# A change to a kernel

A Trainium2 kernel in raw Bass. Each change is traced through the code before it is run; then its result is given, and at the end why.

## The inputs

From the reference program:

~~~python
D_MODEL = 1024
BATCH = 1
SEQ = 256
DEPTH = 2
HEAD_DIM = 64
A_HEADS = 8
A_KV_HEADS = 2
B_GROUPS = ((128, 1), (512, 4), (2048, 16))
B_HEADS_PER_GROUP = 4
B_HEADS = len(B_GROUPS) * B_HEADS_PER_GROUP
GRID_W = 64
ROPE_THETA = 10000.0
Q_BLOCK = 128
N_EXPERTS = 16
N_GROUPS = 4
EXPERTS_PER_GROUP = N_EXPERTS // N_GROUPS
TOP_K = 2
D_EXPERT = 256
LN_EPS = 1e-5
RMS_EPS = 1e-6
DN_ALPHA = (2.0 * DEPTH) ** 0.25
DN_BETA = (8.0 * DEPTH) ** -0.25
A_Q = A_HEADS * HEAD_DIM
A_KV = A_KV_HEADS * HEAD_DIM
B_W = B_HEADS * HEAD_DIM
B_OUT = B_HEADS_PER_GROUP * HEAD_DIM
N_IN = A_Q + 2 * A_KV + 3 * B_W + 2 * D_MODEL
IN_SPLITS = (A_Q, A_Q + A_KV, A_Q + 2 * A_KV, A_Q + 2 * A_KV + B_W,
             A_Q + 2 * A_KV + 2 * B_W, A_Q + 2 * A_KV + 3 * B_W)
N_MEM = 256
N_BRANCH = 4
BRANCH_WIDTH = D_MODEL // N_BRANCH
IN_WIDTH = 9 * BRANCH_WIDTH
RET_HEADS = BRANCH_WIDTH // HEAD_DIM
RET_CHUNK = 128
POOL_WINDOWS = (2, 4, 8, 16)
POOL_GROUPS = len(POOL_WINDOWS)
def setup_inputs(seed=0):
    out = dict(first_inputs(seed))
    for name, value in second_inputs(seed + 1).items():
        if name != "x":
            out[name + "_2"] = value
    return out
def setup_inputs(seed=0):
    import zlib
    import numpy as np
    out = dict(_drawn_inputs(seed))
    spreads = {}
    factors = {'b_ada': 2.77,
     'q_norm_g': 8.0,
     'k_norm_g': 8.0,
     'norm_mem_g_2': 8.0,
     'ret_norm_g_2': 6.711,
     'pool_scale_2': 4.303,
     'na_q_norm_g_2': 8.0,
     'na_k_norm_g_2': 8.0,
     'na_rpb_2': 64.0,
     'mem_q_norm_g_2': 8.0,
     'mem_k_norm_g_2': 8.0,
     'norm_ffn_g_2': 2.978}
    for name, (base, spread) in spreads.items():
        noise = np.random.default_rng([zlib.crc32(name.encode()), seed]).standard_normal(out[name].shape)
        drawn = base * np.exp(spread * noise) if base else spread * noise
        out[name] = __import__('jax').numpy.asarray(drawn.astype(out[name].dtype))
    for name, factor in factors.items():
        out[name] = (out[name] * factor).astype(out[name].dtype)
    return out
~~~

## The kernel

This version passes the check below. Parts that the changes do not touch are left out, as marked.

~~~python
import math
from collections import deque
from contextlib import ExitStack
import numpy as np
import concourse.bass as bass
from concourse import mybir
F32 = mybir.dt.float32
F32R = mybir.dt.float32r
ALU = mybir.AluOpType
ACT = mybir.ActivationFunctionType
AX = mybir.AxisListType
P = 128
D = 1024
S = 256
HD = 64
L = 2
NE = 16
FF = 2816
ALPHA = (2.0 * L) ** 0.25
LN_EPS = 1e-5
# ... lines 21 to 24 left out
COLS = {}
# ... lines 26 to 37 left out
N_CONS = _spans(CONS, [("ident", 128), ("cos1", 64), ("sin1", 64), ("cos2", 64), ("sin2", 64),
# ... lines 39 to 42 left out
    cons = np.zeros((P, N_CONS), f)
    def put(name, a):
        cons[:, CONS[name][0]:CONS[name][1]] = a
# ... lines 46 to 49 left out
    row, col = (t // 64).astype(f), (t % 64).astype(f)
# ... lines 51 to 69 left out
        lo, hi = np.clip(t - w // 2, 0, S), np.clip(t + w // 2, 0, S)
# ... lines 71 to 77 left out
class Queues:
# ... lines 79 to 83 left out
    def wait(self, eng, deps):
        for d in deps:
# ... lines 86 to 91 left out
            if self.seen[eng].get(s, 0) < v:
                self.seen[eng][s] = v
                self.q[eng].append(("wait", s, v))
    def mark(self, label):
        self.marks.append((label, {e: sum(1 for i in q if i[0] == "op") for e, q in self.q.items()}))
    def op(self, eng, fn, *deps, sig=True):
        self.wait(eng, deps)
        if sig:
            self.n[eng] = self.n.get(eng, 0) + 1
        self.q[eng].append(("op", fn, (eng, 1) if sig else None))
        return (eng, self.n.get(eng, 0))
    def dma(self, eng, sem, out, src, *deps):
        self.wait(eng, deps)
        self.n[sem] = self.n.get(sem, 0) + 16
        self.q[eng].append(("op", lambda e: e.dma_start(out, src), (sem, 16)))
        return (sem, self.n[sem])
def plan(nc, T, dr, units, real):
    Q = Queues()
    op, dma = Q.op, Q.dma
# ... lines 111 to 147 left out
    def unit(src, a, b, split=True):
        i = st["use"]
        st["use"] += 1
        if not real:
            units.append((src, a, b, split))
            return (i, None, None, None)
        pump()
        if split:
            j = spl_no[i] % NSPL
            hi = T["whi"][j][:, 0:a * b].rearrange("p (a b) -> p a b", a=a)
            lo = T["wlo"][j][:, 0:a * b].rearrange("p (a b) -> p a b", a=a)
            return (i, hi, lo, prepared[i])
        raw = T["raw"][i % NRAW][:, 0:a * b].rearrange("p (a b) -> p a b", a=a)
        return (i, raw, None, landed[i])
    def done(u, tok):
        i = u[0]
        if real:
            if units[i][3]:
                held[spl_no[i]] = tok
            else:
                released[i] = tok
            pump()
    if not real:
        full = op
        def op(eng, fn, *deps, sig=True):
            return None
        def dma(*a):
            return None
    ring = deque((b, None) for b in range(8))
    def take():
        b, free = ring.popleft()
        return b, T["ps"][b], free
    def put(b, tok):
        ring.append((b, tok))
    def col(name, j=0, n=1):
        a = COLS[name][0] + j
        return T["cols"][:, a:a + n]
# ... lines 185 to 192 left out
    def small(n):
        if small_at[0] + n > T["small"].shape[1]:
            small_at[0] = 0
        a = small_at[0]
        small_at[0] += n
        return T["small"][:, a:a + n]
    H = (T["Hh"], T["Hl"])
    B = (T["Bh"], T["Bl"])
    x, T1, T2, G, AR = T["x"], T["T1"], T["T2"], T["G"], T["AR"]
# ... lines 202 to 204 left out
    def mm(out, lhsT, rhs, start, stop, *deps, sig=False):
        return op("pe", lambda e: e.matmul(out, lhsT, rhs, start=start, stop=stop), *deps, sig=sig)
    def mm3(out, lhsT, rhs, start, stop, *deps, sig=False):
        (lh, ll), (rh, rl) = lhsT, rhs
        mm(out, lh, rh, start, False, *deps)
        mm(out, lh, rl, False, False)
        return mm(out, ll, rh, False, stop, sig=sig)
    def tr(out, src, *deps, sig=False):
        return op("pe", lambda e: e.transpose(out, src, ident), *deps, sig=sig)
    def act(out, src, func, *deps, **k):
        return op("act", lambda e: e.activation(out, src, func, **k), *deps)
    def tt(out, a, b, o, *deps, eng="dve"):
        return op(eng, lambda e: e.tensor_tensor(out, a, b, o), *deps)
    def ts(out, a, s1, s2, o0, o1, *deps, eng="dve"):
        if o1 is None:
            return op(eng, lambda e: e.tensor_scalar(out, a, s1, None, o0), *deps)
        return op(eng, lambda e: e.tensor_scalar(out, a, s1, s2, o0, o1), *deps)
    def stt(out, a, s, b, o0, o1, *deps):
        return op("dve", lambda e: e.scalar_tensor_tensor(out=out, in0=a, scalar=s, in1=b, op0=o0, op1=o1), *deps)
# ... lines 224 to 229 left out
    def split(hi, lo, src, *deps):
        t1 = act(hi, src, ACT.Copy, *deps)
        t2 = tt(lo, src, hi.bitcast(F32), ALU.subtract, t1, *deps)
        return [t1, t2]
    def rsqrt(ap, n, scale, eps, *deps):
        t = ts(ap, ap, scale, eps, ALU.mult, ALU.add, *deps)
        return op("pool", lambda e: e.tensor_tensor(ap, ap, T["mhalf"][:, 0:n], ALU.pow), t, tok["mhalf"])
    def proj_T(u, rhs, n_k, blk0, out, *deps, k0=0):
        last = None
        for j in range(2):
            for k in range(n_k):
                c = (blk0 + j) * P
                last = mm3(out[:, j * S:(j + 1) * S],
                           (u[1][:, k, c:c + P], u[2][:, k, c:c + P]) if real else (0, 0),
                           (rhs[0][:, k0 + k, :], rhs[1][:, k0 + k, :]), k == 0, k == n_k - 1,
                           u[3], *deps, sig=(j == 1 and k == n_k - 1))
        return last
    def proj_tok256(u, lhs, out, *deps):
        last = None
# ... lines 249 to 255 left out
    def w_unit8(w, c0, n=256):
        return w[:, c0:c0 + n].rearrange("(k p) c -> p k c", p=P)
    def tok_proj(w, c0, lhs, *deps):
        u = unit(w_unit8(w, c0), 8, S)
        b, ps, free = take()
        t = proj_tok256(u, lhs, ps, free, *deps)
        done(u, t)
        return b, ps, t
    def T_proj(w, c0, rhs, *deps):
        u = unit(w_unit8(w, c0), 8, S)
        b, ps, free = take()
# ... lines 267 to 291 stand in the diff
    tok["rows"] = dma("act", "s_rows", T["rows"][:, :], dr["rows"].partition_broadcast(P))
    csil = T["csil"]
# ... lines 294 to 315 stand in the diff
        b, ps, free = take()
        m = mod_cols(l, part)
        t = op("pe", lambda e, o=ps[0:8, 0:P]: e.transpose(o, m, ident), mod_tok[(l, part)], free, tok["cons"])
        t = copy(T["crow"][0:8, 0:P], ps[0:8, 0:P], t)
        put(b, t)
        toks = []
        for h in range(2):
            b, ps, free = take()
            last = None
            for j in range(4):
                kk = 4 * h + j
# ... lines 327 to 332 left out
    def ln(src, dst, *deps):
        sb = small(12)
        for h in range(2):
            t = op("dve", lambda e, h=h: e.bn_stats(sb[:, 6 * h:6 * h + 6], src[:, 512 * h:512 * h + 512]), *deps)
        mv = small(2)
        t = op("dve", lambda e: e.bn_aggr(mv, sb), t)
        t = rsqrt(mv[:, 1:2], 1, 1.0, LN_EPS, t)
        return ts(dst, src, mv[:, 0:1], mv[:, 1:2], ALU.subtract, ALU.mult, t)
    def rms(src, dst, junk, *deps):
        ss = small(1)
# ... lines 343 to 374 stand in the diff
        ss = small(n)
        t = red(ss, tmp, ALU.add, t0)
        t = rsqrt(ss, n, 1.0 / HD, RMS_EPS, t)
        t_src = tt(dst, src, ss.unsqueeze(2).broadcast_to([P, n, HD]), ALU.mult, t, *deps)
# ... lines 379 to 388 left out
    def head_softmax(Sb, n, qscale, toks_in, src=None, *deps):
# ... lines 390 to 394 left out
        es = [act(Sb[:, i, :], frm[:, i, :], ACT.Exp, t, bias=mx[:, i:i + 1], scale=qscale,
# ... lines 396 to 414 left out
    def pv(h, n_g, PT, v, toks, dst_blk, v_tok):
# ... lines 416 to 418 left out
        b, ps, free = pair["b"]
        last = None
# ... lines 421 to 426 left out
        res = last
# ... lines 428 to 433 left out
    free_B = [None]
    B_tok = {}
    def pipeline(heads, filler, per=1):
        n = len(heads)
        for i in range(n + 2):
            if i < n:
                heads[i][0]()
            for _ in range(per):
                next(filler, None)
            if 0 <= i - 2 < n:
                heads[i - 2][2]()
            if 0 <= i - 1 < n:
# ... lines 446 to 457 stand in the diff
                for c in range(2):
                    for f in range(2):
                        a = (i % 4) * 2 + f
                        last = mm3(acc[2 * t + c][1][:, :],
                                   (B[0][:, a, t * P:(t + 1) * P], B[1][:, a, t * P:(t + 1) * P]),
                                   (u[1][:, f, c * 512:(c + 1) * 512], u[2][:, f, c * 512:(c + 1) * 512])
                                   if real else (0, 0),
                                   i == 0 and f == 0, i == n - 1 and f == 1, u[3], act_done[i],
                                   acc[2 * t + c][2], sig=(f == 1))
                    if i == n - 1:
# ... lines 468 to 506 stand in the diff
        kd3 = kd.rearrange("p (b s) -> p b s", s=S)
        vd = arena(3072, 1536).rearrange("p (t c) -> p t c", t=2)
        PT = arena(4608, 1536)
        qaT = arena(6144, 1024).rearrange("p (j s) -> p j s", j=4)
        kaT = arena(7168, 256)
        va = arena(7424, 256).rearrange("p (t c) -> p t c", t=2)
# ... lines 513 to 519 stand in the diff
            dst = qa[:, t, :].rearrange("p (h d) -> p h d", d=HD)
            gq = row("qn", 64 * l, 64).unsqueeze(1).broadcast_to([P, 8, HD])
            tc_ = copy(qa[:, t, :].rearrange("p (j a d) -> p j a d", a=2, j=4),
                       bs[t][1][:, :].rearrange("p (a j d) -> p j a d", a=2, j=4), ts_[t], fa)
            put(bs[t][0], tc_)
            tq, _ = head_rms(dst, dst, gq, tmp, 8, tc_, h_toks)
# ... lines 526 to 531 left out
        b, ps, t_p = tok_proj(w, 512, H, h_toks)
# ... lines 533 to 538 left out
        tk, _ = head_rms(kav, kav, gk, T2[:, 0:256].rearrange("p (h d) -> p h d", d=HD), 4, t1, h_toks)
        for t in range(2):
# ... lines 541 to 545 left out
            tk = rotate(v[:, :, :, 0], v[:, :, :, 1], v[:, :, :, 0], v[:, :, :, 1], c, s, t4, tk)
        t_vd, t_qd, t_kd = [], [], []
        for i in range(3):
            b, ps, t_p = tok_proj(w, 2304 + S * i, H)
            e = copy(vd[:, :, S * i:S * i + S], ps[:, :].rearrange("p (t c) -> p t c", t=2), t_p, fa,
# ... lines 551 to 562 stand in the diff
            b, ps, free = take()
            last = None
            for j in range(2):
# ... lines 566 to 572 left out
        b, ps, free = take()
# ... lines 574 to 578 left out
        g_tok = []
        def gates():
            for i in range(8):
                b, ps, t_p = T_proj(w, 3072 + S * i, H)
                e = copy(G3[:, 2 * i:2 * i + 2, :], ps[:, :].rearrange("p (b s) -> p b s", b=2), t_p, free_G[0],
                         eng="dve" if i % 2 else "act")
# ... lines 585 to 590 stand in the diff
        t_al = tok["alibi"]
        al = T["TB"][:, 0:1536].rearrange("p (t g s) -> p t g s", t=2, g=3)
        bufs = [T1[:, 0:1536], T2[:, 0:1536]]
        state = {}
        pt_free = [[fa, t_qa]]
        al_used = []
        def dilated(j, i):
            Sb = bufs[i % 2].rearrange("p (t n) -> p t n", t=2)
            def s1():
                toks = []
# ... lines 601 to 625 left out
        pipeline([dilated(j, j) for j in range(4)], gates(), per=2)
        free_TB[0] = al_used
        def globl(h, i):
# ... lines 629 to 640 left out
            def s2():
                state[("t", i)], state[i] = probs_T(Sb, 1, pt, state[("p", i)], pt_free[0])
            def s3():
# ... lines 644 to 671 stand in the diff
        for m in range(4):
# ... lines 673 to 679 stand in the diff
        m_toks = []
        for uu in range(2):
            u = unit(dr["w_pa"][l][:, uu * 512:uu * 512 + 512].rearrange("(k p) c -> p k c", p=P), 4, 512)
            for mm_ in range(2):
                m = 2 * uu + mm_
                b, ps, free = take()
# ... lines 686 to 706 stand in the diff
        x_toks = residual_ln(ys, G[:, 0:1024], G[:, 1024:2048], G[:, 2048:3072], gb, lg, lb,
                             lambda t: T1[:, 1024 * t:1024 * t + 1024], [state[11], state[10], state[9], state[8]])
# ... lines 709 to 728 stand in the diff
                             lambda t: G[:, 1024 * t:1024 * t + 1024], [y])
        free_G[0] = x_toks
# ... lines 731 to 740 stand in the diff
        out = []
        for t in range(2):
            v = tmp(t)
            es = []
            for c in range(2):
                b, ps, ty = ys[t][c]
                e = tt(v[:, 512 * c:512 * c + 512], ps[:, :], gate[:, 512 * c:512 * c + 512], ALU.mult, ty,
                       g_tok, deps)
# ... lines 749 to 760 stand in the diff
        for t in range(2):
            for k in range(8):
                last = mm(ps[:, 16 * t:16 * t + 16], Hf[:, k, t * P:(t + 1) * P],
                          col("router", 16 * k, 16), k == 0, k == 7, h_toks, free, sig=(t == 1 and k == 7))
        R = T["R"]
# ... lines 766 to 771 stand in the diff
        e_sc = e
        e = tt(sel.rearrange("p (t e) -> p t e", t=2), sc.rearrange("p (t e) -> p t e", t=2), rb, ALU.add, e,
               tok["rows"])
        s4 = sel.rearrange("p (g e) -> p g e", e=4)
        rank, cmp_ = r(64, 32), r(96, 32)
# ... lines 777 to 781 left out
        for a in range(4):
            for b_ in range(a + 1, 4):
                sa, sb = s4[:, :, a:a + 1], s4[:, :, b_:b_ + 1]
# ... lines 785 to 806 left out
        e = tt(rank, rank, sc, ALU.mult, e)
        tot = r(192, 2)
        e = red(tot, rank.rearrange("p (t e) -> p t e", t=2), ALU.add, e)
# ... lines 810 to 821 stand in the diff
            for j in range(2):
                k = 2 * m + j
                last = mm(ps[:, j * S:(j + 1) * S], ident[0:16, k:k + 1].broadcast_to([16, P]),
                          T["crow"][0:16, :], True, True, e, free, sig=(j == 1))
            c = copy(G[:, 512 * m:512 * m + 512], ps[:, :], last, free_G[0], eng="act" if m % 2 else "dve")
# ... lines 827 to 832 stand in the diff
        src = row("dec", 0, 16)
        e = ts(z, src, -1.0, None, ALU.mult, None, tok["rows"])
        e = tt(a, z, src, ALU.min, e)
        e = act(u, a, ACT.Exp, e)
        e1 = ts(w, u, 1.0, None, ALU.add, None, e)
# ... lines 838 to 847 left out
    def to_T(src, dst, toks, *deps):
        b, ps, free = take()
        last = None
        for blk in range(2):
            for t in range(2):
                last = tr(ps[:, blk * S + t * P:blk * S + t * P + P], src[:, t, blk * P:(blk + 1) * P], toks, free,
                          sig=(blk == 1 and t == 1))
# ... lines 855 to 859 left out
    def second_layer(l, x_toks, t_gam):
        w = dr["w_in2"][l]
        xn = T1[:, :].rearrange("p (t d) -> p t d", t=2)
        def t2(a):
            return arena(a * 512, 512)
        fa = free_AR[0]
# ... lines 866 to 868 left out
        for i, n in enumerate(names):
            tiles[n] = t2(i)
        def v3(n):
# ... lines 872 to 892 stand in the diff
                              vh(T1[:, 512:1024]), 8, t_in, fa, h2, hr_last[0])
            hr_last[0] = ts_
            return t, ts_
        Q.mark(f"B{l} proj")
        t_mk, t_s = hr(pk[:, :], "mk", "mk", tk)
# ... lines 898 to 910 stand in the diff
                c = con("cos2")[:, 32 * t:32 * t + 32].unsqueeze(1).broadcast_to([P, 4, 32])
                s = con("sin2")[:, 32 * t:32 * t + 32].unsqueeze(1).broadcast_to([P, 4, 32])
                v = v3(name)[:, t, :].rearrange("p (h two i) -> p h two i", two=2, i=32)
# ... lines 914 to 916 left out
        b, ps, t_p = tok_proj(w, 2 * S, H)
        t_rv = copy(tiles["rv"], ps[:, :], t_p, fa, eng="dve")
        put(b, t_rv)
        ud = unit(dr["decay_m"].rearrange("p (a s) -> p a s", s=512), 2, 512, split=False)
# ... lines 921 to 930 left out
        b, ps, t_p = tok_proj(w, 4 * S, H)
# ... lines 932 to 971 left out
        b, ps, t_p = tok_proj(w, 7 * S, H)
# ... lines 973 to 995 left out
        b, ps, free = take()
        last = None
# ... lines 998 to 1006 left out
        b, ps, free = take()
# ... lines 1008 to 1013 left out
        es = []
# ... lines 1015 to 1020 left out
        b, ps, t = to_T(r3, None, t_r)
# ... lines 1022 to 1028 left out
        bias = T["TB"][:, :].rearrange("p (a s) -> p a s", s=S)
        t_bias = tt(bias, bias, con("mask").unsqueeze(1).broadcast_to([P, 8, S]), ALU.add, t_nab)
        b_used = []
        state = {}
        G3 = G[:, :].rearrange("p (b s) -> p b s", s=S)
        g_tok = {}
# ... lines 1035 to 1087 left out
        free_AR[0] = pt_free[0]
# ... lines 1089 to 1094 left out
        m_toks = []
        s_done = [state[7], state[6], state[5], state[4]]
        prev = {}
        for z, n in enumerate(order):
# ... lines 1099 to 1104 left out
            for m in range(4):
# ... lines 1106 to 1108 left out
                tv_ = T1[:, 512 * m:512 * m + 512]
# ... lines 1110 to 1112 left out
                else:
                    e = tt(gv, gv, ps[:, :], ALU.mult, last, g_tok[n])
                    put(b, e)
                    e = tt(tv_, tv_, gv, ALU.add, e, prev[m], eng="pool" if m % 2 else "dve")
# ... lines 1117 to 1124 stand in the diff
        free_B[0] = last
        B_tok.clear()
        Q.mark(f"B{l} wout")
# ... lines 1128 to 1134 stand in the diff
                put(bs[t][0], e)
                xs[t].append(e)
# ... lines 1137 to 1149 stand in the diff
        for t in range(2):
            for c in range(2):
                xv = x[:, t, 512 * c:512 * c + 512]
                b, ps, _ = acc[2 * t + c]
                e = tt(xv, xv, ps[:, :], ALU.add, y[2 * t + c])
                put(b, e)
                out[t].append(e)
# ... lines 1157 to 1164 stand in the diff
        xt = first_layer(l, xt)
    for l in range(L):
        xt = second_layer(l, xt, t_gam)
# ... lines 1168 to 1170 left out
    Q.wait("sp", [("s_out", 32)])
    return Q
def build(nc, dr):
    ctx = ExitStack()
    with ctx:
        def sb(name, shape, dt=F32):
            return ctx.enter_context(nc.sbuf_tensor(name, shape, dt))
        T = {
            "raw": [sb(f"raw{i}", [P, 2048]) for i in range(NRAW)],
            "whi": [sb(f"whi{i}", [P, 2048], F32R) for i in range(NSPL)],
            "wlo": [sb(f"wlo{i}", [P, 2048], F32R) for i in range(NSPL)],
# ... lines 1182 to 1191 stand in the diff
        plan(nc, T, dr, units, False)
        Q = plan(nc, T, dr, units, True)
        sems = {}
# ... lines 1195 to 1206 left out
        def _(e):
            emit("sp", e)
        @block.gpsimd
        def _(e):
# ... lines 1211 to 1227 left out
    router = a["w_router"].reshape(8, P, NE).transpose(1, 0, 2).reshape(P, -1)
    cols = np.concatenate([columns(a["c"]), columns(a["b_ada"]), columns(a["norm_mix_g_2"]),
                           columns(a["norm_mem_g_2"]), columns(a["norm_ffn_g_2"]), columns(a["pool_scale_2"]),
                           router, pw], 1)
# ... lines 1232 to 1249 left out
    feed, dr = {}, {}
# ... lines 1251 to 1253 left out
        dr[k] = nc.dram_tensor("in_" + k, v.shape, F32, kind="ExternalInput").ap()
# ... lines 1255 to 1258 left out
~~~

## The check

Each version is built for the chip and then run in the instruction-level simulator with its race detector on. The run must end, and the outputs must be finite and agree with the reference within bounds. A version can fail by a data race, a semaphore race, a deadlock, NaN or inf, wrong values, a read of memory that it has not written, or a refusal by the build. The simulator fills memory that was never written with NaN and refuses most reads of bytes that still belong to an earlier tile. The race detector takes semaphore waits and drains, with what follows from them, as order. Queue order serves between TensorE's matmuls and transposes, except in the row-tile case below; on another engine it does not order a compute instruction's write after an earlier compute instruction's read, whatever the distance. It also counts as data races, when nothing orders them, two engines on one PSUM bank and 32-partition quadrant, reads included; two matmuls from different row tiles of one tiling mode into one bank and quadrant; and two Pool instructions in which different Q7 cores both read or both write the same 16 partitions, the cores being counted from each operand's start partition. A wait on an engine's compute instruction covers its earlier compute instructions. Most reads of SBUF or PSUM bytes last written under another tensor's name are refused, padding included.

## Change 1, to the kernel above

~~~diff
--- before.py
+++ after.py
@@ -267,25 +267,41 @@
         t = proj_T(u, rhs, 8, 0, ps, free, *deps)
         done(u, t)
         return b, ps, t
-    def tok_proj512(w, rhs_cols, n_kt, lhs, *deps):
+    def tok_proj512(w, rhs_cols, n_kt, lhs, dep, *deps):
         bs = [take() for _ in range(2)]
-        last = None
-        n_u = n_kt // 4
-        for a in range(n_u):
-            u = unit(w[a * 512:(a + 1) * 512, rhs_cols:rhs_cols + 512].rearrange("(k p) c -> p k c", p=P), 4, 512)
-            toks = []
-            for t in range(2):
+        us = [unit(w[a * 512:(a + 1) * 512, rhs_cols:rhs_cols + 512].rearrange("(k p) c -> p k c", p=P), 4, 512)
+              for a in range(n_kt // 4)]
+        toks = []
+        for t in range(2):
+            for a, u in enumerate(us):
                 for k in range(4):
                     kk = 4 * a + k
                     last = mm3(bs[t][1][:, :],
                                (lhs[0][:, kk, t * P:(t + 1) * P], lhs[1][:, kk, t * P:(t + 1) * P]),
                                (u[1][:, k, :], u[2][:, k, :]) if real else (0, 0),
-                               kk == 0, kk == n_kt - 1, u[3], bs[t][2], *deps, sig=(k == 3))
-                toks.append(last)
-            done(u, last)
+                               kk == 0, kk == n_kt - 1, u[3], bs[t][2], dep(t, kk), *deps, sig=(k == 3))
+                if t == 1:
+                    done(u, last)
+            toks.append(last)
         return bs, toks
+    def tok_proj_two(w, cs, lhs, dep):
+        us = [unit(w_unit8(w, c), 8, S) for c in cs]
+        bs = [take() for _ in cs]
+        res = []
+        for t in range(2):
+            for u, (b, ps, free) in zip(us, bs):
+                for k in range(8):
+                    last = mm3(ps[:, t * S:(t + 1) * S],
+                               (lhs[0][:, k, t * P:(t + 1) * P], lhs[1][:, k, t * P:(t + 1) * P]),
+                               (u[1][:, k, :], u[2][:, k, :]) if real else (0, 0), k == 0, k == 7,
+                               u[3], dep(t, k), free, sig=(k == 7))
+                if t == 1:
+                    done(u, last)
+                    res.append((b, ps, last))
+        return res
     tok = {}
     tok["mhalf"] = op("pool", lambda e: e.memset(T["mhalf"][:, :], -0.5))
+    tok["ones"] = op("pool", lambda e: e.memset(T["ones"][:, :], 1.0))
     tok["cons"] = dma("act", "s_cons", T["cons"][:, :], dr["cons"])
     tok["cols"] = dma("act", "s_cols", T["cols"][:, :], dr["cols"])
     tok["x"] = dma("act", "s_x", x[:, :, :], dr["x"].rearrange("(t p) d -> p t d", p=P))
@@ -294,22 +310,53 @@
     t_c = act(csil[:, :], col("c", 0, 8), ACT.Silu, tok["cols"])
     modT = T["modT"]
     mod_tok = {}
-    def mod_part(l, part):
-        b, ps, free = take()
-        last = None
-        for a in range(4):
-            u = unit(w_unit8(dr["w_ada"][l], part * D + a * S), 8, S, split=False)
-            for j in range(2):
-                for k in range(8):
-                    last = mm(ps[:, 2 * a + j:2 * a + j + 1], u[1][:, k, j * P:(j + 1) * P] if real else 0,
-                              csil[:, k:k + 1], k == 0, k == 7, u[3], t_c, free, sig=(j == 1 and k == 7))
-            done(u, last)
-        m = modT[:, 48 * l + 8 * part:48 * l + 8 * part + 8]
-        t = tt(m, ps[:, 0:8], col("b_ada", 48 * l + 8 * part, 8), ALU.add, last, tok["cols"])
-        put(b, t)
-        if part in (1, 4):
-            t = ts(m, m, 1.0, None, ALU.add, None, t)
-        mod_tok[(l, part)] = t
+    mod_list = [(0, 1), (0, 0), (0, 2), (0, 4), (0, 3), (0, 5), (1, 1), (1, 0), (1, 2), (1, 4), (1, 3), (1, 5)]
+    mod_work = deque((l, part, h, a) for l, part in mod_list for h in range(2) for a in range(2))
+    mod_acc = [AR[:, 7936 + 512 * i:8448 + 512 * i] for i in range(2)]
+    mod_free = [None, None]
+    mod_pend = []
+    def mod_final():
+        while mod_pend:
+            l, part, h, acc, e = mod_pend.pop(0)
+            b, ps, free = take()
+            for j in range(4):
+                last = mm(ps[:, j:j + 1], acc[:, j * P:(j + 1) * P], T["ones"][:, 0:1], True, True, e, free,
+                          tok["ones"], sig=(j == 3))
+            mod_free[h] = last
+            a = 48 * l + 8 * part + 4 * h
+            t = tt(modT[:, a:a + 4], ps[:, 0:4], col("b_ada", a, 4), ALU.add, last, tok["cols"])
+            put(b, t)
+            if part in (1, 4):
+                t = ts(modT[:, a:a + 4], modT[:, a:a + 4], 1.0, None, ALU.add, None, t)
+            mod_tok.setdefault((l, part), []).append(t)
+    def mod_step(n=1):
+        for _ in range(n):
+            if not mod_work:
+                mod_final()
+                return
+            l, part, h, a = mod_work.popleft()
+            c0 = part * D + h * 512
+            u = unit(dr["w_ada"][l][a * 512:(a + 1) * 512, c0:c0 + 512].rearrange("(k p) c -> p k c", p=P), 4, 512,
+                     split=False)
+            acc = mod_acc[h]
+            e = mod_run.get(h)
+            for k in range(4):
+                wk = u[1][:, k, :] if real else acc
+                c = csil[:, 4 * a + k:4 * a + k + 1]
+                if a == 0 and k == 0:
+                    e = ts(acc, wk, c, None, ALU.mult, None, u[3], t_c, mod_free[h])
+                else:
+                    e = stt(acc, wk, c, acc, ALU.mult, ALU.add, u[3], e)
+            mod_run[h] = e
+            done(u, e)
+            mod_final()
+            if a == 1:
+                mod_pend.append((l, part, h, acc, e))
+    mod_run = {}
+    def mod_until(l, part):
+        while any(w_[0:2] == (l, part) for w_ in mod_work):
+            mod_step()
+        mod_final()
     def mod_cols(l, part):
         return modT[:, 48 * l + 8 * part:48 * l + 8 * part + 8]
     def mod_bcast(l, part, out, *deps):
@@ -343,32 +390,34 @@
         t = act(junk, src, ACT.Square, *deps, accum_out=ss)
         t = rsqrt(ss, 1, 1.0 / D, RMS_EPS, t)
         return ts(dst, src, ss, None, ALU.mult, None, t)
-    def to_H(src, scale, bias, src_toks, *deps):
+    def to_H(src, scale, bias, src_toks, scr, *deps):
         toks = []
-        for kp in range(4):
-            b, ps, free = take()
-            last = None
-            for j in range(2):
-                for t in range(2):
-                    k = 2 * kp + j
-                    last = tr(ps[:, j * S + t * P:j * S + (t + 1) * P], src[:, t, k * P:(k + 1) * P],
-                              src_toks[t], free, tok["cons"], sig=(j == 1 and t == 1))
-            es = []
-            for j in range(2):
-                k = 2 * kp + j
-                o, i = T2[:, k * S:(k + 1) * S], ps[:, j * S:(j + 1) * S]
-                if bias is None and kp % 2:
-                    e = act(o, i, ACT.Copy, last, *deps, scale=scale[:, k:k + 1])
-                elif bias is None:
-                    e = ts(o, i, scale[:, k:k + 1], None, ALU.mult, None, last, *deps)
-                elif kp % 2:
-                    e = act(o, i, ACT.Identity, last, *deps, scale=scale[:, k:k + 1], bias=bias[:, k:k + 1])
-                else:
-                    e = ts(o, i, scale[:, k:k + 1], bias[:, k:k + 1], ALU.mult, ALU.add, last, *deps)
-                es.append(e)
-            put(b, es)
-            v = T2[:, 2 * kp * S:(2 * kp + 2) * S].rearrange("p (k s) -> p k s", k=2)
-            toks += es + split(H[0][:, 2 * kp:2 * kp + 2, :], H[1][:, 2 * kp:2 * kp + 2, :], v, es)
+        f3 = scr.rearrange("p (k s) -> p k s", s=S)
+        for t in range(2):
+            mine = []
+            for kq in range(2):
+                b, ps, free = take()
+                for j in range(4):
+                    k = 4 * kq + j
+                    last = tr(ps[:, j * P:(j + 1) * P], src[:, t, k * P:(k + 1) * P], src_toks[t], free,
+                              tok["cons"], sig=(j == 3))
+                es = []
+                for j in range(4):
+                    k = 4 * kq + j
+                    o, i = f3[:, k, t * P:(t + 1) * P], ps[:, j * P:(j + 1) * P]
+                    if bias is None and kq:
+                        e = act(o, i, ACT.Copy, last, *deps, scale=scale[:, k:k + 1])
+                    elif bias is None:
+                        e = ts(o, i, scale[:, k:k + 1], None, ALU.mult, None, last, *deps)
+                    elif kq:
+                        e = act(o, i, ACT.Identity, last, *deps, scale=scale[:, k:k + 1], bias=bias[:, k:k + 1])
+                    else:
+                        e = ts(o, i, scale[:, k:k + 1], bias[:, k:k + 1], ALU.mult, ALU.add, last, *deps)
+                    es.append(e)
+                put(b, es)
+                v = (slice(None), slice(4 * kq, 4 * kq + 4), slice(t * P, (t + 1) * P))
+                mine += es + split(H[0][v], H[1][v], f3[v], es)
+            toks.append(mine)
         return toks
     def head_rms(src, dst, g, tmp, n, *deps):
         t0 = act(tmp, src, ACT.Square, *deps)
@@ -446,12 +495,13 @@
                 heads[i - 1][1]()
         for _ in filler:
             pass
-    def ffn(n, ug, uu, ud, comb, h_toks, *deps):
-        acc = [take() for _ in range(4)]
-        act_done = {}
-        pe_done = {}
+    def ffn(n, ug, uu, ud, comb, h_toks, hook, tail, *deps):
+        acc = []
+        act_done, pe_done, half_done = {}, {}, {}
         y = []
         def down(i):
+            if not acc:
+                acc.extend(take() for _ in range(4))
             u = unit(*ud(i))
             last = None
             for t in range(2):
@@ -468,39 +518,54 @@
                         y.append(last)
             done(u, last)
             pe_done[i] = last
-        for i in range(n + 1):
-            if i < n:
-                ug_ = unit(*ug(i))
-                bg, pg, fg = take()
-                tg = proj_T(ug_, H, 8, 0, pg, fg, h_toks)
-                done(ug_, tg)
-                uu_ = unit(*uu(i))
-                bu, pu, fu = take()
-                tu = proj_T(uu_, H, 8, 0, pu, fu)
-                done(uu_, tu)
-                s = T1[:, (i % 2) * 512:(i % 2) * 512 + 512]
-                e = act(s, pg[:, :], ACT.Silu, tg, act_done.get(i - 2), *deps)
-                put(bg, e)
-                e = tt(s, s, pu[:, :], ALU.mult, e, tu)
-                put(bu, e)
-                if comb is not None:
-                    s3 = s.rearrange("p (f t) -> p f t", f=2)
-                    cb, ct = comb(i)
-                    e = tt(s3, s3, cb.unsqueeze(1).broadcast_to([P, 2, S]), ALU.mult, e, ct, eng="pool")
-                a = (i % 4) * 2
-                hi, lo = B[0][:, a:a + 2, :], B[1][:, a:a + 2, :]
-                s3 = s.rearrange("p (f t) -> p f t", f=2)
-                act_done[i] = split(hi, lo, s3, e, pe_done.get(i - 4), free_B[0])
+        def finish(i):
+            s = T1[:, (i % 2) * 512:(i % 2) * 512 + 512]
+            s3 = s.rearrange("p (f t) -> p f t", f=2)
+            e = half_done[i]
+            if comb is not None:
+                cb, ct = comb(i)
+                e = tt(s3, s3, cb.unsqueeze(1).broadcast_to([P, 2, S]), ALU.mult, e, ct, eng="pool")
+            a = (i % 4) * 2
+            act_done[i] = split(B[0][:, a:a + 2, :], B[1][:, a:a + 2, :], s3, e, pe_done.get(i - 4), free_B[0])
+        lag = 2 if comb is not None else 1
+        tu = None
+        for i in range(n):
+            ug_ = unit(*ug(i))
+            bg, pg, fg = take()
+            tg = proj_T(ug_, H, 8, 0, pg, fg, h_toks)
+            done(ug_, tg)
+            uu_ = unit(*uu(i))
+            bu, pu, fu = take()
+            tu = proj_T(uu_, H, 8, 0, pu, fu)
+            done(uu_, tu)
+            s = T1[:, (i % 2) * 512:(i % 2) * 512 + 512]
+            e = act(s, pg[:, :], ACT.Silu, tg, act_done.get(i - 2), *deps)
+            put(bg, e)
+            e = tt(s, s, pu[:, :], ALU.mult, e, tu)
+            put(bu, e)
+            half_done[i] = e
+            hook(i)
+            if lag == 2 and i == 0:
+                continue
+            if lag == 2 and i == 1:
+                finish(0)
+            finish(i)
+            if i == n - 1:
+                tail(tu)
             if i >= 1:
                 down(i - 1)
+        down(n - 1)
         free_B[0] = pe_done[n - 1]
         return acc, y, tu
     def first_layer(l, x_toks):
         w = dr["w_in"][l]
         xn = T1[:, :].rearrange("p (t d) -> p t d", t=2)
         t_n = [ln(x[:, t, :], xn[:, t, :], x_toks[t], free_T1[0]) for t in range(2)]
-        h_toks = to_H(xn, mod_cols(l, 1), mod_cols(l, 0), t_n, mod_tok[(l, 0)], mod_tok[(l, 1)],
-                      free_H[0], free_T2[0])
+        mod_until(l, 1)
+        mod_until(l, 0)
+        h_t = to_H(xn, mod_cols(l, 1), mod_cols(l, 0), t_n, T2, mod_tok[(l, 0)], mod_tok[(l, 1)],
+                   free_H[0], free_T2[0])
+        h_toks = h_t[0] + h_t[1]
         Q.mark(f"A{l} proj")
         qd, kd = arena(0, 1536), arena(1536, 1536)
         qd3 = qd.rearrange("p (b s) -> p b s", s=S)
@@ -513,7 +578,8 @@
         ka = arena(7680, 256).rearrange("p (t c) -> p t c", t=2)
         qa = arena(4608, 1024).rearrange("p (t c) -> p t c", t=2)
         fa = free_AR[0]
-        bs, ts_ = tok_proj512(w, 0, 8, H, h_toks)
+        bs, ts_ = tok_proj512(w, 0, 8, H, lambda t, k: h_t[t])
+        feed = mod_feed(l)
         qa_t = []
         for t in range(2):
             tmp = T1[:, 512 * t:512 * t + 512].rearrange("p (h d) -> p h d", d=HD)
@@ -551,12 +617,14 @@
                      eng="dve" if i % 2 else "act")
             put(b, e)
             t_vd.append(e)
+            next(feed, None)
         for dst, c0, lst in ((qd, 768, t_qd), (kd, 1536, t_kd)):
             for i in range(3):
                 b, ps, t_p = T_proj(w, c0 + S * i, H)
                 e = copy(dst[:, 512 * i:512 * i + 512], ps[:, :], t_p, fa, eng="dve" if i % 2 else "act")
                 put(b, e)
                 lst.append(e)
+                next(feed, None)
         Q.mark(f"A{l} qkT")
         t_qa = []
         for jp in range(2):
@@ -585,6 +653,7 @@
                 put(b, e)
                 g_tok.append(e)
                 free_H[0] = t_p
+                next(feed, None)
                 yield
         if l == 0:
             tok["alibi"] = dma("pool", "s_tab", T["TB"][:, 0:1536], dr["alibi"])
@@ -644,28 +713,13 @@
                 pt_free[0] = pv(h, 1, pt, lambda g, kt: va[:, kt, 64 * (h // 4):64 * (h // 4) + 64],
                                 state[("t", i)], h // 2, t_va)
             return s1, s2, s3
-        def mods():
-            for part in (2, 4, 3, 5):
-                if l == 0:
-                    mod_part(0, part)
-                yield
-            if l == 0:
-                mod_part(1, 1)
-                yield
-                mod_part(1, 0)
-                yield
-                yield
-            else:
-                yield
-        mg = mods() if l == 0 else later_mods()
-        Q.mark(f"A{l} global")
-        pipeline([globl(h, 4 + h) for h in range(8)], mg)
+        pipeline([globl(h, 4 + h) for h in range(8)], feed)
         free_AR[0] = pt_free[0]
         Q.mark(f"A{l} merge")
-        sg = []
-        for i in range(4):
-            v = G[:, 1024 * (3 - i):1024 * (4 - i)]
-            sg.append(act(v, v, ACT.Sigmoid, g_tok))
+        sg = [None] * 4
+        for i in (2, 3, 0, 1):
+            v = G[:, 1024 * i:1024 * (i + 1)]
+            sg[i] = act(v, v, ACT.Sigmoid, g_tok)
         u = unit(dr["w_pb"][l].rearrange("(k p) c -> p k c", p=P), 2, D)
         last = None
         tb = []
@@ -673,7 +727,7 @@
             b, ps, free = take()
             last = proj_T(u, B, 2, 2 * m, ps, free, B_tok[4], B_tok[5], k0=4)
             v = G[:, 2048 + 512 * m:2048 + 512 * m + 512]
-            e = tt(v, v, ps[:, :], ALU.mult, last, sg)
+            e = tt(v, v, ps[:, :], ALU.mult, last, sg[2 + m // 2])
             put(b, e)
             tb.append(e)
         done(u, last)
@@ -686,21 +740,23 @@
                 last = proj_T(u, B, 4, 2 * mm_, ps, free, [B_tok[i] for i in range(4)])
                 v = G[:, 512 * m:512 * m + 512]
                 vb = G[:, 2048 + 512 * m:2048 + 512 * m + 512]
-                e = tt(v, v, ps[:, :], ALU.mult, last, sg)
+                e = tt(v, v, ps[:, :], ALU.mult, last, sg[m // 2])
                 put(b, e)
                 e = tt(v, v, vb, ALU.add, e, tb[m], eng="pool")
                 v3 = v.rearrange("p (k s) -> p k s", k=2)
-                m_toks += split(H[0][:, 2 * m:2 * m + 2, :], H[1][:, 2 * m:2 * m + 2, :], v3, e, free_H[0])
+                m_toks.append(split(H[0][:, 2 * m:2 * m + 2, :], H[1][:, 2 * m:2 * m + 2, :], v3, e, free_H[0]))
             done(u, last)
         free_B[0] = last
         B_tok.clear()
         Q.mark(f"A{l} wout")
-        gb = mod_bcast(l, 2, G[:, 0:1024], m_toks)
+        mod_until(l, 2)
         lg = dma("pool", "s_lng", G[:, 1024:2048], dr["ln1_g"][l].partition_broadcast(P), m_toks)
         lb = dma("pool", "s_lnb", G[:, 2048:3072], dr["ln1_b"][l].partition_broadcast(P), m_toks)
         ys = [[None, None], [None, None]]
         for c in range(2):
-            bs, ts_ = tok_proj512(dr["w_out"][l], 512 * c, 8, H, m_toks)
+            bs, ts_ = tok_proj512(dr["w_out"][l], 512 * c, 8, H, lambda t, k: m_toks[k // 2])
+            if c == 0:
+                gb = mod_bcast(l, 2, G[:, 0:1024], m_toks)
             for t in range(2):
                 ys[t][c] = (bs[t][0], bs[t][1], ts_[t])
             free_H[0] = ts_[1]
@@ -709,20 +765,35 @@
         free_G[0] = x_toks
         Q.mark(f"A{l} ln2+router")
         t_n = [ln(x[:, t, :], xn[:, t, :], x_toks[t], x_toks) for t in range(2)]
-        h_toks = to_H(xn, mod_cols(l, 4), mod_cols(l, 3), t_n, mod_tok[(l, 3)], mod_tok[(l, 4)], free_H[0],
-                      [state[11], state[10]])
-        t_comb = router(h_toks)
-        g2 = mod_bcast(l, 5, T1[:, 1024:2048], h_toks)
-        lg = dma("pool", "s_lng", T2[:, 0:1024], dr["ln2_g"][l].partition_broadcast(P), h_toks, t_comb)
-        lb = dma("pool", "s_lnb", T2[:, 1024:2048], dr["ln2_b"][l].partition_broadcast(P), h_toks, t_comb)
+        mod_until(l, 4)
+        mod_until(l, 3)
+        h_t = to_H(xn, mod_cols(l, 4), mod_cols(l, 3), t_n, T2, mod_tok[(l, 3)], mod_tok[(l, 4)], free_H[0],
+                   [state[11], state[10]])
+        h_toks = h_t[0] + h_t[1]
+        t_rank, r_used = router_scores(h_toks)
+        late = {}
+        lg = dma("pool", "s_lng", T2[:, 0:1024], dr["ln2_g"][l].partition_broadcast(P), h_toks, r_used)
+        lb = dma("pool", "s_lnb", T2[:, 1024:2048], dr["ln2_b"][l].partition_broadcast(P), h_toks, r_used)
         Q.mark(f"A{l} experts")
         CB = G[:, :].rearrange("p (e s) -> p e s", s=S)
+        def hook(i):
+            if i == 0:
+                late["row"] = comb_rows(t_rank)
+            if i == 1:
+                late["comb"] = comb_bcast(late["row"])
+            if l == 0 or i < 4:
+                mod_step()
+            if i == 12:
+                mod_until(l, 5)
+                late["g2"] = mod_bcast(l, 5, T1[:, 1024:2048], h_toks)
         acc, y, tu = ffn(NE,
                          lambda i: (w_unit8(dr["w_g"][l, i], 0), 8, S),
                          lambda i: (w_unit8(dr["w_u"][l, i], 0), 8, S),
                          lambda i: (dr["w_d"][l, i].rearrange("(k p) c -> p k c", p=P), 2, D),
-                         lambda i: (CB[:, i, :], t_comb), h_toks, h_toks)
+                         lambda i: (CB[:, i, :], late["comb"]), h_toks, hook,
+                         (lambda tok_: None) if l == 0 else (lambda tok_: mem_start(0, tok_)), h_toks)
         Q.mark(f"A{l} end")
+        g2 = late["g2"]
         free_H[0] = tu
         ys = [[(acc[2 * t + c][0], acc[2 * t + c][1], y[2 * t + c]) for c in range(2)] for t in range(2)]
         x_toks = residual_ln(ys, T1[:, 1024:2048], T2[:, 0:1024], T2[:, 1024:2048], g2, lg, lb,
@@ -731,10 +802,18 @@
         free_T1[0] = x_toks
         free_T2[0] = x_toks
         return x_toks
-    def later_mods():
-        for part in (2, 4, 3, 5):
-            mod_part(1, part)
-            yield
+    def mod_feed(l):
+        if l == 0:
+            for _ in range(12):
+                mod_step()
+                yield
+        else:
+            for _ in range(8):
+                mod_step()
+                yield
+        mod_step(0)
+        mod_final()
+        yield
     free_TB = [None]
     free_T1, free_T2, free_G, free_H, free_AR = [None], [None], [None], [None], [None]
     def residual_ln(ys, gate, lng, lnb, g_tok, lg_tok, lb_tok, tmp, deps):
@@ -749,12 +828,18 @@
                 put(b, e)
                 es.append(e)
             e = stt(x[:, t, :], x[:, t, :], ALPHA, v, ALU.mult, ALU.add, es)
-            e = ln(x[:, t, :], v, e)
-            e = tt(v, v, lng, ALU.mult, e, lg_tok)
-            e = tt(x[:, t, :], v, lnb, ALU.add, e, lb_tok, eng="pool" if t == 0 else "dve")
+            sb = small(12)
+            for hh in range(2):
+                e1 = op("dve", lambda e_, hh=hh, sb=sb, xv=x[:, t, :]: e_.bn_stats(
+                    sb[:, 6 * hh:6 * hh + 6], xv[:, 512 * hh:512 * hh + 512]), e)
+            mv = small(2)
+            e1 = op("dve", lambda e_, sb=sb, mv=mv: e_.bn_aggr(mv, sb), e1)
+            r = rsqrt(mv[:, 1:2], 1, 1.0, LN_EPS, e1)
+            e = stt(v, x[:, t, :], mv[:, 0:1], lng, ALU.subtract, ALU.mult, e1, lg_tok)
+            e = stt(x[:, t, :], v, mv[:, 1:2], lnb, ALU.mult, ALU.add, e, r, lb_tok)
             out.append(e)
         return out
-    def router(h_toks):
+    def router_scores(h_toks):
         Hf = T2[:, :].rearrange("p (k s) -> p k s", k=8)
         b, ps, free = take()
         last = None
@@ -766,6 +851,7 @@
         def r(a, n):
             return R[:, a:a + n]
         sc, sel = r(0, 32), r(32, 32)
+        r_used = last
         e = act(sc, ps[:, 0:32], ACT.Sigmoid, last)
         put(b, e)
         rb = row("rb", 0, 16).unsqueeze(1).broadcast_to([P, 2, 16])
@@ -810,12 +896,17 @@
         e = op("dve", lambda e_: e_.reciprocal(tot, tot), e)
         e = tt(rank.rearrange("p (t e) -> p t e", t=2), rank.rearrange("p (t e) -> p t e", t=2),
                tot.unsqueeze(2).broadcast_to([P, 2, 16]), ALU.mult, e)
+        return e, r_used
+    def comb_rows(e):
+        rank = T["R"][:, 64:96]
         b, ps, free = take()
         for t in range(2):
             last = op("pe", lambda e_, t=t, ps=ps: e_.transpose(ps[0:16, t * P:(t + 1) * P], rank[:, 16 * t:16 * t + 16], ident),
                       e, free)
         e = copy(T["crow"][0:16, :], ps[0:16, 0:S], last)
         put(b, e)
+        return e
+    def comb_bcast(e):
         outs = []
         for m in range(8):
             b, ps, free = take()
@@ -827,6 +918,17 @@
             put(b, c)
             outs.append(c)
         return outs
+    mem_state = {}
+    def mem_start(l, last_H):
+        mn = AR[:, 0:2048].rearrange("p (t d) -> p t d", t=2)
+        um = unit(dr["mem"].rearrange("(t p) d -> p t d", p=P), 2, D, split=False)
+        t_n = []
+        for t in range(2):
+            m = um[1][:, t, :] if real else T1[:, 0:D]
+            t_n.append(rms(m, mn[:, t, :], AR[:, 4096 + 1024 * t:5120 + 1024 * t], um[3], free_AR[0]))
+        done(um, t_n)
+        mem_state["h"] = to_H(mn, col("mem_g", 8 * l, 8), None, t_n, AR[:, 2048:4096], last_H, tok["cols"])
+        mem_state["n"] = t_n
     gam = T["gam"]
     def decays():
         z, a, u, w, d, r_, m = (T["R"][:, 16 * i:16 * i + 16] for i in range(7))
@@ -872,21 +974,16 @@
             return tiles[n].rearrange("p (t c) -> p t c", t=2)
         def vh(ap):
             return ap.rearrange("p (h d) -> p h d", d=HD)
-        Q.mark(f"B{l} mem")
         t_nab = dma("pool", "s_tab", T["TB"][:, :], dr["na_b"][:, l].rearrange("p t h s -> p (t h s)"), free_TB[0])
-        um = unit(dr["mem"].rearrange("(t p) d -> p t d", p=P), 2, D, split=False)
-        t_n = []
-        for t in range(2):
-            m = um[1][:, t, :] if real else T1[:, 0:D]
-            t_n.append(rms(m, xn[:, t, :], T2[:, 1024 * t:1024 * t + 1024], um[3], free_T1[0], free_T2[0]))
-        done(um, t_n)
-        h_toks = to_H(xn, col("mem_g", 8 * l, 8), None, t_n, free_H[0], tok["cols"], t_n)
-        bk, pk, tk = tok_proj(dr["w_kv"][l], 0, H, h_toks)
-        bv, pvs, tv = tok_proj(dr["w_kv"][l], S, H)
-        t_mem = t_n + h_toks
+        ms = dict(mem_state)
         Q.mark(f"B{l} x")
-        t_n = [rms(x[:, t, :], xn[:, t, :], T2[:, 1024 * t:1024 * t + 1024], x_toks[t], t_mem) for t in range(2)]
-        h2 = to_H(xn, col("mix_g", 8 * l, 8), None, t_n, tv, t_n)
+        t_n = [rms(x[:, t, :], xn[:, t, :], T2[:, 1024 * t:1024 * t + 1024], x_toks[t], free_T1[0], free_T2[0])
+               for t in range(2)]
+        (bk, pk, tk), (bv, pvs, tv) = tok_proj_two(dr["w_kv"][l], (0, S), H, lambda t, k: ms["h"][t])
+        t_mem = ms["h"][0] + ms["h"][1]
+        h_t = to_H(xn, col("mix_g", 8 * l, 8), None, t_n, T2, tv, t_n)
+        h2 = h_t[0] + h_t[1]
+        fa = [fa, t_mem, ms["n"]]
         hr_last = [None]
         def hr(src_ps, name, g, t_in):
             t, ts_ = head_rms(vh(src_ps), vh(tiles[name]), row(g, 64 * l, 64).unsqueeze(1).broadcast_to([P, 8, HD]),
@@ -898,13 +995,13 @@
         put(bk, t_s)
         t_mv = copy(tiles["mv"], pvs[:, :], tv, fa)
         put(bv, t_mv)
-        b, ps, t_p = tok_proj(w, 3 * S, H, h2)
+        (b, ps, t_p), rq_p = tok_proj_two(w, (3 * S, 0), H, lambda t, k: h_t[t])
         t_rg = act(tiles["rg"], ps[:, :], ACT.Silu, t_p, fa)
         put(b, t_rg)
         rot = {}
         prev = None
         for n, name in enumerate(("rq", "rk")):
-            b, ps, t_p = tok_proj(w, n * S, H)
+            b, ps, t_p = rq_p if n == 0 else tok_proj(w, n * S, H)
             e = copy(tiles[name], ps[:, :], t_p, fa)
             put(b, e)
             for t in range(2):
@@ -1117,8 +1214,8 @@
                 prev[m] = e
                 used.append(e)
                 if z == 3:
-                    m_toks += split(H[0][:, 2 * m:2 * m + 2, :], H[1][:, 2 * m:2 * m + 2, :],
-                                    tv_.rearrange("p (k s) -> p k s", k=2), e, free_H[0])
+                    m_toks.append(split(H[0][:, 2 * m:2 * m + 2, :], H[1][:, 2 * m:2 * m + 2, :],
+                                        tv_.rearrange("p (k s) -> p k s", k=2), e, free_H[0]))
             done(u, last)
             g_used[slot] = used
         free_G[0] = [g_used[0], g_used[1]]
@@ -1128,7 +1225,7 @@
         x_t = [None, None]
         xs = [[], []]
         for c in range(2):
-            bs, ts_ = tok_proj512(dr["w_out2"][l], 512 * c, 8, H, m_toks)
+            bs, ts_ = tok_proj512(dr["w_out2"][l], 512 * c, 8, H, lambda t, k: m_toks[k // 2])
             for t in range(2):
                 xv = x[:, t, 512 * c:512 * c + 512]
                 e = tt(xv, xv, bs[t][1][:, :], ALU.add, ts_[t], t_n)
@@ -1137,13 +1234,15 @@
             free_H[0] = ts_[1]
         t_n = [rms(x[:, t, :], xn[:, t, :], T2[:, 1024 * t:1024 * t + 1024], xs[t], m_toks, pt_free[0])
                for t in range(2)]
-        h3 = to_H(xn, col("ffn_g", 8 * l, 8), None, t_n, free_H[0], t_n)
+        h3 = to_H(xn, col("ffn_g", 8 * l, 8), None, t_n, T2, free_H[0], t_n)
+        h3 = h3[0] + h3[1]
         Q.mark(f"B{l} ffn")
         wf, wd = dr["w_ff1"][l], dr["w_ff2"][l]
         acc, y, tu = ffn(11, lambda i: (w_unit8(wf, S * i), 8, S),
                          lambda i: (w_unit8(wf, FF + S * i), 8, S),
                          lambda i: (wd[S * i:S * i + S, :].rearrange("(k p) c -> p k c", p=P), 2, D),
-                         None, h3, h3)
+                         None, h3, lambda i: None,
+                         (lambda tok_: mem_start(1, tok_)) if l == 0 else (lambda tok_: None), h3)
         Q.mark(f"B{l} end")
         free_H[0] = tu
         out = [[], []]
@@ -1157,8 +1256,8 @@
         free_T1[0] = [y, h3]
         free_T2[0] = h3
         return out
-    mod_part(0, 1)
-    mod_part(0, 0)
+    mod_until(0, 1)
+    mod_until(0, 0)
     t_gam = decays()
     xt = [tok["x"], tok["x"]]
     for l in range(L):
@@ -1182,10 +1281,10 @@
             "Hh": sb("Hh", [P, 8, S], F32R), "Hl": sb("Hl", [P, 8, S], F32R),
             "Bh": sb("Bh", [P, 8, S], F32R), "Bl": sb("Bl", [P, 8, S], F32R),
             "x": sb("xs", [P, 2, D]), "T1": sb("T1", [P, 2048]), "T2": sb("T2", [P, 2048]),
-            "G": sb("G", [P, 4096]), "AR": sb("AR", [P, 8704]),
+            "G": sb("G", [P, 4096]), "AR": sb("AR", [P, 8960]),
             "cons": sb("cons_s", [P, N_CONS]), "cols": sb("cols_s", [P, N_COLS]), "rows": sb("rows_s", [P, N_ROWS]),
             "csil": sb("csil", [P, 8]), "modT": sb("modT", [P, 96]), "crow": sb("crow", [16, S]), "TB": sb("TB", [P, 2048]), "R": sb("R", [P, 200]), "gam": sb("gam", [P, 16]),
-            "small": sb("small", [P, 240]), "mhalf": sb("mhalf", [P, 8]),
+            "small": sb("small", [P, 200]), "ones": sb("ones", [P, 2]), "mhalf": sb("mhalf", [P, 8]),
             "ps": [ctx.enter_context(nc.psum_tensor(f"ps{i}", [P, 512], F32)) for i in range(8)],
         }
         units = []
~~~

### Trace

1. Hunks in order.
- `tok_proj512` holds two units and loops t outermost; new `tok_proj_two`; `T["ones"]` memset on Pool.
- `mod_part` becomes `mod_step`/`mod_final`/`mod_until`, with DVE accumulation in `AR[:, 7936:8960]`.
- `to_H` runs per token half, with a scratch argument.
- `ffn` gains `hook`, `tail`, a lag and lazy `acc`.
- `first_layer`: `feed`, per-region sigmoid tokens, `m_toks` nested, moved `mod_bcast`, split router, `mem_start` as tail.
- `residual_ln` fuses the normalisation into two `stt`.
- `router` splits into `router_scores`, `comb_rows`, `comb_bcast`.
- `second_layer`: memory part hoisted to AR, `fa` extended, paired projections.
- AR 8704→8960, `small` 240→200, `ones` 2 columns.

2. Modulation count. `mod_list` has 12 parts × 2 halves × 2 = 48 steps. Start: 8. Layer 0 feed: 12, which is (0,2),(0,4),(0,3). Layer 0 hooks: 16, which is (0,5),(1,1),(1,0),(1,2). Layer 1 feed: 8, (1,4),(1,3). Layer 1 hooks i<4: 4, (1,5). Total 48. Each `mod_tok` reader is preceded by its `mod_until`, whose last line is `mod_final()`, so both halves are in the list. The feed gets 3+6+8 = 17 calls before the global pipeline, which is enough for 13 yields.

3. Can an accumulator be overwritten before the PE reads it? Step (part,0,0) writes `acc` 0 after `mod_free[0]`. The pending entry for half 0 was flushed by `mod_final()` in step (previous part,1,0), so that token is already the new one. Half 1 is flushed in step (part,0,0), before (part,1,0) writes. Each `stt` waits for the previous `e`, so in-place accumulation on DVE is ordered. `csil[:, 4 * a + k]` matches row block a·512+k·128. The raw slot is released by the last `stt`, and a wait on it covers the three before.

4. The reduction: `acc[:, j*P:(j+1)*P]` as lhsT [128,128] with `ones[:, 0:1]` gives column sums on partitions, which is the required transposed vector. It is plain F32, N=1, as the removed code had with `csil[:, k:k+1]`. Four `start=True` matmuls share a bank. The Trainium skill's PSUM page says the first-matmul flag clears bits, not data, and each of these groups is a single matmul, so earlier columns keep their values.

5. Do `AR[:, 7936:8960]` bytes meet other tenants? First-layer arenas printed end at 7680+256 = 7936. Second-layer tiles reach above, but modulation is finished at hook 12 of layer 1, and tile writers wait for later PE projections, which cover the earlier `mod_final` matmuls. No overlap remains open.

6. `to_H`: for t, two banks of four 128-column transposes. Bank kq=0 is evacuated only by DVE and kq=1 only by ACT, so no bank has two readers. `f3[:, k, t*P:(t+1)*P]` agrees with `Hf`'s `p (k s)` layout. The splits wait for `es`, and `es` waited for `*deps`, so H is written after its last reader. `T2` is passed as a tensor handle to `scr.rearrange`, where other lines slice first; the language's own example calls `tensor.rearrange`, so nothing printed makes this a refusal.

7. `tok_proj512`: for t=0, kk 0..7 accumulate in bank 0; t=1 in bank 1. `m_toks[k // 2]` names the split of blocks 2m and 2m+1, appended in order m=0..3 in both layers. In `tok_proj_two` the t=0 group in columns 0:256 ends before the t=1 `start` in the same bank, so clearing bits harms nothing. Two units are held at once; the slot counts and `pump` are left out. With at least two split slots, the previous tenant is already `done`.

8. `ffn` with lag 2. i=0: project, Silu, hook(0) runs `comb_rows`, continue. i=1: hook(1) sets `late["comb"]`, then finish(0), finish(1), down(0). i=2: T1 slot 0 waits for `act_done[0]`, now set. i=7: finish writes B slot 3 after `pe_done[3]`, set by down(3) at i=4. i=15: finish, tail, down(14), then down(15). PSUM: 4 accumulators plus two working banks or one helper bank, at most 6 of 8. `acc` is filled before its first use.

9. `crow`: `comb_rows` writes it at hook 0, `comb_bcast` reads at hook 1, `mod_bcast` rewrites at hook 12. That copy waits for a PE transpose queued after the reading matmuls, so it is ordered. CB in G is written after `free_G[0]`, the first residual's `x_toks`. The T2 loads of ln2 wait for `h_toks` and `r_used`, which cover every reader of `Hf`. Gate 5 goes to `T1[:, 1024:2048]`, while experts use only 0:1024.

10. `residual_ln`: the first new `stt` overwrites v after `e1`, and `e1` follows the `stt` that read v. It reads `mv[:, 0:1]` while `rsqrt` changes only `mv[:, 1:2]`. The last `stt` waits for `r` and `lb_tok`, and rewrites x after both `bn_stats`. Algebra: (x−mean)·g·rstd+b, unchanged.

11. `mem_start`: does it overwrite live AR or H? AR 0:6144 is written after `free_AR[0]`, the last PV token, set in both layer kinds. H is written after `tu`, the last up-projection. The following down projections read B, not H. Later tile writes wait for `fa = [fa, t_mem, ms["n"]]`, covering the scratch and the transposes' reads. `ms = dict(mem_state)` is taken before `mem_start(1)` replaces the entry. `to_H` for x waits for `tv`, the last K/V matmul, so the memory H is finished with.

12. Sigmoids: regions 2, 3 feed `sg[2 + m // 2]`, regions 0, 1 feed `sg[m // 2]`; columns 512m and 2048+512m match. 

13. Does shortening `small` by 40 columns expose reuse? The ring has no waits of its own. A reuse is about 200 columns later; a LayerNorm takes 14, a head RMS 4 or 8. Softmax allocation is left out, but the dilated heads' score buffers alternate every two heads, so engines have met several times within that distance.

14. Space: +256−40+2 = 218 columns, 872 bytes per partition. NRAW, NSPL, N_CONS, N_COLS and N_ROWS are left out, so the total cannot be formed. The matching cut of `small` is no proof of fit.

15. Weighing: no printed access is unordered and no value is used before its definition. The riskiest new access is the early memory normalisation into AR and H inside the expert tail; `free_AR[0]` and `last_H` in `mem_start`, with the extended `fa`, close it. Remaining risk is SBUF space and the unseen unit ring. The forecast is that the version passes.

Verdict before the run: it passes the check (chance of passing: 77 in 100).

### Result

The version passed the check.

## Why change 1 passed

A near version produced NaN or inf:

~~~text
NonfiniteError: ps2 has 512 nan elements, 50%
~~~

From that version to this one:

~~~diff
--- before.py
+++ after.py
@@ -785,4 +785,5 @@
                 mod_step()
             if i == 12:
+                mod_until(l, 5)
                 late["g2"] = mod_bcast(l, 5, T1[:, 1024:2048], h_toks)
         acc, y, tu = ffn(NE,
~~~

The place that could most easily break is the last modulation half. `mod_step` calls `mod_final()` before `mod_pend.append(...)`, so a finished half reaches `modT` only at a later call.

The 48 steps end exactly in layer 1: 8 at start, 12 and 16 in layer 0, 8 in the layer 1 feed, 4 in hooks under `i < 4`. The step at hook 3 appends half 1 of part (1, 5), and no later `mod_step` runs in that loop. In layer 0, the step at hook 4 flushes half 1 of part (0, 5).

`mod_until(l, 5)` at hook 12 finds no work left, but its closing `mod_final()` reduces the pending half and writes its four columns before `mod_bcast` reads eight.

The near version lacks that call. `mod_tok[(1, 5)]` already holds half 0's token, so the lookup succeeds and half of `mod_cols` is memory never written. `mod_bcast` transposes it into `ps[0:8, 0:P]`: 8 × 128 = 1024 elements, of which 4 × 128 = 512 are NaN, the message's "512 nan elements, 50%". The message does not name the instruction; the copy out of `ps[0:8, 0:P]` into `T["crow"]` is the likely one.

The rule comes from the code, with the check's NaN fill.

On a chip. No chip run of this version is shown, and a pass in the simulator leaves that open.

The trace in hindsight. The forecast was right. Step 2 decided this risk: it counted the 48 steps and closed every reader with `mod_until`, "whose last line is `mod_final()`", which is the flush the near version lacks. It did not spell out that hook 3 leaves the layer 1 half pending, and step 15 ranked `mem_start` as riskier.

Steps 5, 7, 13 and 14 rested partly on left-out lines: the second-layer tile names, the unit ring, the softmax allocations and the constants for the space sum. The pass settles the doubts over `scr.rearrange`, the fit in SBUF and the shorter `small` for this check.

To carry over. When a change defers the last stage of each work item to the next call, count the calls up to the final item and find the line that flushes it before its reader; a token from the item's first half does not show that the second half was written.
